# A change to a kernel

A Trainium2 kernel in raw Bass. Each change is traced through the code before it is run; then its result is given, and at the end why.

## The inputs

From the reference program:

~~~python
D_MODEL = 1024
BATCH = 1
SEQ = 1024
DEPTH = 2
DEC_BATCH = 8
DEC_SEQ = 16
PAST_LEN = 1024
CHUNK = 64
N_A = DEPTH // 2
N_B = DEPTH - N_A
HGRN_EXPAND = 128
A_WIDTH = D_MODEL
A_HEADS = A_WIDTH // HGRN_EXPAND
A_DK = HGRN_EXPAND
A_DV = A_WIDTH // A_HEADS
B_HEADS = 16
Q_LORA = 512
KV_LORA = 256
NOPE_DIM = 128
ROPE_DIM = 64
B_DV = 128
B_WIDTH = B_HEADS * B_DV
Q_BLOCK = 128
ROPE_BASE = 10000.0
EPS = 1e-6
NEG_INF = -1e30
ATTN_SCALE = (NOPE_DIM + ROPE_DIM) ** -0.5
ALPHA = (2 * DEPTH) ** 0.25
BETA = (8 * DEPTH) ** -0.25
kernel_name = 'hybrid_hgrn2_mla_yoco_stream_step'
_drawn_inputs = setup_inputs
def setup_inputs(seed: int = 0) -> dict:
    key = jax.random.key(seed)
    ks = jax.random.split(key, 20)
    nrm = lambda k, shp, s: jax.random.normal(k, shp, jnp.float32) * s
    return {
        'x_prompt': nrm(ks[0], (BATCH, SEQ, D_MODEL), 1.0),
        'x_sample': nrm(ks[1], (DEC_BATCH, DEC_SEQ, D_MODEL), 1.0),
        'state_hgrn': nrm(ks[2], (N_A, DEC_BATCH, A_HEADS, A_DK, A_DV), 0.5),
        'cache_ckv': nrm(ks[3], (DEC_BATCH, PAST_LEN, KV_LORA), 1.0),
        'cache_krope': nrm(ks[4], (DEC_BATCH, PAST_LEN, ROPE_DIM), 1.0),
        'w_in_a': nrm(ks[5], (N_A, D_MODEL, 4 * A_WIDTH), D_MODEL ** -0.5),
        'lb_gamma': nrm(ks[6], (N_A + 1, A_WIDTH), 0.1),
        'a_norm_g': 1.0 + nrm(ks[7], (N_A, A_DV), 0.02),
        'w_out_a': nrm(ks[8], (N_A, A_WIDTH, D_MODEL), BETA * A_WIDTH ** -0.5),
        'w_dkv': nrm(ks[9], (D_MODEL, KV_LORA + ROPE_DIM), D_MODEL ** -0.5),
        'kv_norm_g': 1.0 + nrm(ks[10], (KV_LORA,), 0.02),
        'w_uk': nrm(ks[11], (KV_LORA, B_HEADS, NOPE_DIM), KV_LORA ** -0.5),
        'w_uv': nrm(ks[12], (KV_LORA, B_HEADS, B_DV), KV_LORA ** -0.5),
        'w_in_b': nrm(ks[13], (N_B, D_MODEL, Q_LORA + B_WIDTH), D_MODEL ** -0.5),
        'q_norm_g': 1.0 + nrm(ks[14], (N_B, Q_LORA), 0.02),
        'w_uq': nrm(ks[15], (N_B, Q_LORA, B_HEADS * (NOPE_DIM + ROPE_DIM)), Q_LORA ** -0.5),
        'w_out_b': nrm(ks[16], (N_B, B_WIDTH, D_MODEL), BETA * B_WIDTH ** -0.5),
        'ln_g': 1.0 + nrm(ks[17], (DEPTH, D_MODEL), 0.02),
        'ln_b': nrm(ks[18], (DEPTH, D_MODEL), 0.02),
    }
def setup_inputs(seed=0):
    import zlib
    import numpy as np
    out = dict(_drawn_inputs(seed))
    spreads = {}
    factors = {'cache_ckv': 5.324,
     'cache_krope': 8.0,
     'a_norm_g': 8.0,
     'kv_norm_g': 2.73,
     'w_uk': 3.165,
     'q_norm_g': 8.0,
     'w_uq': 2.881}
    for name, (base, spread) in spreads.items():
        noise = np.random.default_rng([zlib.crc32(name.encode()), seed]).standard_normal(out[name].shape)
        drawn = base * np.exp(spread * noise) if base else spread * noise
        out[name] = jnp.asarray(drawn.astype(out[name].dtype))
    for name, factor in factors.items():
        out[name] = (out[name] * factor).astype(out[name].dtype)
    return out
~~~

## The kernel

This version passes the check below. Parts that the changes do not touch are left out, as marked.

~~~python
from contextlib import ExitStack
import numpy as np
import concourse.bass as bass
from concourse import mybir
F32 = mybir.dt.float32
F32R = mybir.dt.float32r
I32 = mybir.dt.int32
ACT = mybir.ActivationFunctionType
ALU = mybir.AluOpType
AX = mybir.AxisListType
P = 128
D = 1024
KD = D // P
SEQ, NSEQ, SLEN, PAST = 1024, 8, 16, 1024
T = SEQ + NSEQ * SLEN
NT = T // P
NPB = SEQ // P
TG = 384
NTG = T // TG
CH = 64
NCH = SEQ // CH
AH = 8
HEADS, QL, KVL, RD, NOPE, DV = 16, 512, 256, 64, 128, 128
# ... lines 24 to 28 left out
BANK = 512
# ... lines 30 to 68 left out
    def sb(self, name, shape, dt=F32):
        return self.ctx.enter_context(self.nc.sbuf_tensor(name, [P] + list(shape), dt))
# ... lines 71 to 75 left out
def round_high(nc, high, x):
    return nc.scalar.activation(high, x, ACT.Identity)
def round_low(nc, low, x, high):
    return nc.vector.tensor_tensor(low, x, high.bitcast(F32), ALU.subtract)
def product(nc, out, left, right, first, last):
    (lh, ll), (rh, rl) = left, right
    nc.tensor.matmul(out, ll, rh, start=first, stop=False)
    nc.tensor.matmul(out, lh, rl, start=False, stop=False)
    return nc.tensor.matmul(out, lh, rh, start=False, stop=last)
GLA_STEPS = ["V0", "V1", "K0", "C0", "S0", "O0", "SI", "K1", "C1", "S1", "OT0", "O1",
             "SO", "SS0", "OT1", "SS1", "SOT"]
def phase_mixer_a(nc, k, x_all):
# ... lines 88 to 90 left out
    with ExitStack() as ctx:
# ... lines 92 to 236 left out
        def _(pe):
# ... lines 238 to 241 left out
            def step(i, h):
# ... lines 243 to 276 left out
                elif s in ("O0", "O1"):
# ... lines 278 to 281 left out
                    for j in range(4):
                        b = 4 * n + j
                        mm = nc.tensor.matmul(out(j), sct[:, j], vn[:, b], start=True, stop=b == 0)
                        if b:
                            mm = nc.tensor.matmul(out(j), blk(qex, b), st[:, b], start=False, stop=True)
                elif s in ("OT0", "OT1", "SOT"):
                    n = ["OT0", "OT1", "SOT"].index(s)
                    pe.wait_ge(on_ready, h * 3 + (n - 2))
                    for j in range(4 if n < 2 else 1):
                        mm = tr(bank, j, on[:, j])
                elif s == "SI":
                    tr(bank, 0, blk(vt, NPB))
                    tr(bank, 1, blk(kdec, NPB))
                    mm = nc.tensor.matmul(out(2), blk(kin, NPB), blk(qin, NPB), start=True, stop=True)
                elif s == "SO":
# ... lines 297 to 300 left out
                    for i in range(NSEQ):
                        mm = nc.tensor.matmul(out(0), qdiag[:, i], sts[:, i], start=False, stop=i == NSEQ - 1)
                else:
                    n = int(s[2])
                    mm = nc.tensor.matmul(out(0, 4), kd8[:], flat(vexp[:, 4 * n:4 * n + 4]), start=True, stop=True)
# ... lines 306 to 317 left out
            def body(h, proj, gla):
# ... lines 319 to 323 left out
                for c in range(4):
# ... lines 325 to 329 left out
                    for tg in range(NTG):
# ... lines 331 to 333 left out
                        for kt in range(KD):
                            cols = slice(tg * TG, (tg + 1) * TG)
                            mm = product(nc, pj[:, c % 2, tg, 0:TG],
# ... lines 337 to 461 left out
        def _(dve):
# ... lines 463 to 485 left out
            def body(h, proj, gla):
# ... lines 487 to 491 left out
                def scores(n):
                    dve.wait_ge(zeroed, 5)
                    dve.wait_ge(pe_did[f"C{n}"], h)
                    nc.vector.copy_predicated(flat(sct[:]), mask_p[:], bank(f"C{n}")).then_inc(out_of[f"C{n}"], 1)
                def states(n):
# ... lines 497 to 501 left out
                    for j in range(4):
# ... lines 503 to 507 left out
                        else:
                            dve.wait_ge(state_step, h * NPB + (c - NPB))
                            last = nc.vector.scalar_tensor_tensor(out=to, in0=st[:, c], scalar=decay_b[:, c:c + 1], in1=cs, op0=ALU.mult, op1=ALU.add)
# ... lines 511 to 522 left out
                def normed(n):
                    w = 4 if n < 2 else 1
                    dve.wait_ge(rs_step, h * 6 + (2 * n - 4))
                    nc.vector.tensor_tensor(on[:, 0:w], osb[:, 0:w], rs[:, 0:w].rearrange("p (a o) -> p a o", o=1).broadcast_to([P, w, P]), ALU.mult).then_inc(on_ready, 1)
                def gated(s, n):
# ... lines 528 to 531 left out
                    cols = slice(4 * P * n, 4 * P * n + w)
                    nc.vector.scalar_tensor_tensor(out=og[:, cols], in0=bank(s)[:, 0:w], scalar=ang[:, 0:1], in1=sg[:, cols], op0=ALU.mult, op1=ALU.mult).then_inc(out_of[s], 1)
                def sample_states(n):
                    dve.wait_ge(pe_did[f"SS{n}"], h)
                    for j in range(4):
                        i = 4 * n + j
                        last = nc.vector.scalar_tensor_tensor(out=sts[:, i], in0=sts[:, i], scalar=decay[:, NCH + i:NCH + i + 1], in1=bank(f"SS{n}")[:, j * P:(j + 1) * P], op0=ALU.mult, op1=ALU.add)
# ... lines 539 to 568 left out
                if proj:
# ... lines 570 to 576 left out
                    for b, o, n, w in ((bp, zp, NCH, CH), (bs, zs, NSEQ, SLEN)):
                        last = nc.vector.tensor_tensor(o, b, b[:, :, w // 2:w // 2 + 1].broadcast_to([P, n, w]), ALU.subtract)
                    for b, o, n, w in ((bp, ep, NCH, CH), (bs, es, NSEQ, SLEN)):
                        last = nc.vector.tensor_tensor(o, b[:, :, w - 1:w].broadcast_to([P, n, w]), b, ALU.subtract)
# ... lines 581 to 621 left out
def phase_output(nc, k, name, nk, w, gated, residual, ln, turn, store):
    with ExitStack() as ctx:
# ... lines 624 to 641 left out
        py = m.ps(n + "_py", [2, 2, BANK])
# ... lines 643 to 694 left out
        def _(pe):
# ... lines 696 to 702 left out
            def body(t, par, ge1, ge2):
# ... lines 704 to 707 left out
                for kt in range(nk):
# ... lines 709 to 711 left out
                    for half in range(2):
                        cols = slice(half * BANK, (half + 1) * BANK)
# ... lines 714 to 763 left out
        def _(dve):
# ... lines 765 to 767 left out
            def turned_low(t, par):
                dve.wait_ge(th_done, t + 1)
                at = k.act_h[:, :, tile_cols(t)]
# ... lines 771 to 814 left out
def phase_latents(nc, k):
# ... lines 816 to 818 left out
    with ExitStack() as ctx:
# ... lines 820 to 918 left out
        def _(act):
# ... lines 920 to 922 left out
            def turned_high(t):
                par, cols = t % 2, slice(t * P, (t + 1) * P)
# ... lines 925 to 930 left out
            for t in tiles:
# ... lines 932 to 936 left out
                nc.scalar.activation(sq[:, 0:KVL], pkv[:, par, 0:KVL], ACT.Square, accum_out=ms[:, 0:1]).then_inc(ms_done, 1)
                act.wait_ge(ms_done, 2 * t + 1)
                nc.scalar.activation(sq[:], pq[:, par], ACT.Square, accum_out=ms[:, 1:2]).then_inc(ms_done, 1)
# ... lines 940 to 943 left out
        def _(dve):
            for i in range(KD):
                dve.wait_ge(wh_ready, i + 1)
                round_low(nc, w_l[:, i], w_raw[:, i % 2], w_h[:, i]).then_inc(wl_ready, 1)
            dve.wait_ge(const_loaded, 64)
            def turned_low(t):
                par, cols = t % 2, slice(t * P, (t + 1) * P)
                if t < NPB:
                    dve.wait_ge(th_k, t + 1)
                    round_low(nc, k.ct_l[:, :, cols], pc[:, par, 0, 0:2 * P].rearrange("p (a q) -> p a q", a=2), k.ct_h[:, :, cols])
                    round_low(nc, k.kr_l[:, cols], pc[:, par, 0, 2 * P:3 * P], k.kr_h[:, cols]).then_inc(tl_k, 1)
                dve.wait_ge(th_q, t + 1)
                round_low(nc, k.cq_l[:, :, cols], pc[:, par, 1].rearrange("p (a q) -> p a q", a=4), k.cq_h[:, :, cols]).then_inc(tl_q, 1)
            for t in tiles:
# ... lines 958 to 966 left out
                nc.vector.tensor_tensor(rt[:, 0], x, both(cos), ALU.mult).then_inc(rope_step, 1)
                nc.vector.tensor_tensor(rt[:, 1], x, both(sin), ALU.mult).then_inc(rope_step, 1)
                dve.wait_ge(rope_step, 2 * t + 2)
                for copy in range(2):
                    nc.vector.tensor_tensor(krn[:, par, copy, 0:half], rt[:, 0, 0], rt[:, 1, 1], ALU.subtract)
                    last = nc.vector.tensor_tensor(krn[:, par, copy, half:], rt[:, 1, 0], rt[:, 0, 1], ALU.add)
                last.then_inc(kr_ready, 1)
                dve.wait_ge(rs_step, 3 * t + 3)
                nc.vector.scalar_tensor_tensor(out=cn[:, par], in0=pkv[:, par, 0:KVL], scalar=rs[:, 0:1], in1=kvg[:], op0=ALU.mult, op1=ALU.mult).then_inc(c_ready, 1)
                nc.vector.scalar_tensor_tensor(out=cqn[:, par], in0=pq[:, par], scalar=rs[:, 1:2], in1=qg[:], op0=ALU.mult, op1=ALU.mult).then_inc(q_ready, 1)
# ... lines 977 to 979 left out
def phase_gates(nc, k):
    d = k.d
    w_in = d["w_in_b"][0].rearrange("(a p) e -> p a e", p=P)
    with ExitStack() as ctx:
# ... lines 984 to 988 left out
        pj = m.ps("g_pj", [2, 3, BANK])
        w_loaded = [m.sem(f"g_w_loaded{i}") for i in range(2)]
        stored = [m.sem(f"g_stored{i}") for i in range(2)]
        wh_ready, wl_ready, proj_done, sigmoid_done, out_done = (m.sem("g_" + s) for s in "wh_ready wl_ready proj_done sigmoid_done out_done".split())
# ... lines 993 to 1002 left out
        def _(sp):
            def body(h, par, later):
                if later:
                    sp.wait_ge(wl_ready, h - 1)
                cols = bass.ds(h * P + QL, P)
                sp.dma_start(w_raw[:, par], w_in[:, :, cols]).then_inc(w_loaded[par], 16)
# ... lines 1009 to 1019 left out
        def _(pe):
            def body(h, par, later):
# ... lines 1022 to 1024 left out
                for tg in range(NTG):
                    cols = slice(tg * TG, (tg + 1) * TG)
                    for kt in range(KD):
                        mm = product(nc, pj[:, par, tg, 0:TG], (w_h[:, par, kt], w_l[:, par, kt]),
                                     (k.act_h[:, kt, cols], k.act_l[:, kt, cols]), kt == 0, kt == KD - 1)
                mm.then_inc(proj_done, 1)
            tiles(pe, body)
        @block.scalar
        def _(act):
            def high(h, par, later):
# ... lines 1035 to 1037 left out
                round_high(nc, w_h[:, par], w_raw[:, par]).then_inc(wh_ready, 1)
# ... lines 1039 to 1057 left out
        def _(dve):
            def low(h, par):
                dve.wait_ge(wh_ready, h + 1)
                round_low(nc, w_l[:, par], w_raw[:, par], w_h[:, par]).then_inc(wl_ready, 1)
            def silu(h, par):
                dve.wait_ge(sigmoid_done, h + 1)
                nc.vector.tensor_tensor(wide(sg[:, par]), pj[:, par, :, 0:TG], wide(sg[:, par]), ALU.mult).then_inc(out_done, 1)
# ... lines 1065 to 1074 left out
QB = SEQ // P
GQ = 2 * P
ORDER = [(0, 0), (1, 3), (0, 1), (1, 2), (1, 1), (0, 2), (1, 0), (0, 3)]
NG = len(ORDER)
STAGE = 4 * 2 * QD + 4 * GQ
UNITS = 2 * NG
def unit(u):
    return u // 4 * 2 + u % 2, u // 2 % 2
def place_of(u):
    G, half = unit(u)
    e, g = ORDER[G]
    return e, 2 * g + half, g
TSTEPS = [(u, i, min(4, 2 * place_of(u)[2] + 2 - i)) for u in range(UNITS)
          for i in range(1 - unit(u)[1], 2 * place_of(u)[2] + 2, 4)]
PROJ = ["QA0", "QA1", "QA2", "QB0", "R0", "R1", "R2", "QB1", "QB2", "UT", "KA0", "KA1", "KB0", "KB1",
        "V0", "V1", "QL", "V2", "V3"]
READS = ["QA0", "QA1", "QA2", "QB0", "R0", "QB1", "R1", "QB2", "UT", "KA0", "R2", "KA1", "KB0", "KB1",
         "V0", "V1", "QL", "V2", "V3"]
PROJ_BANK = [i % 8 for i in range(12)] + [4, 5, 6, 7, 4, 5, 6]
NP = len(PROJ)
# ... lines 1095 to 1100 stand in the diff
WPARTS = len(PIECES)
def phase_heads(nc, k):
    d = k.d
    with ExitStack() as ctx:
        m = Core(nc, ctx)
        OUK, OUV, WW = 4 * 2 * QD, 4 * 2 * QD + 2 * GQ, STAGE
        w_raw = k.stage
        w_h = m.sb("h_w_h", [WW], F32R)
        w_l = m.sb("h_w_l", [WW], F32R)
        qn_h, qn_l = m.sb("h_qn_h", [2, T], F32R), m.sb("h_qn_l", [2, T], F32R)
# ... lines 1111 to 1117 stand in the diff
        cos, sin = m.sb("h_cos", [T]), m.sb("h_sin", [T])
        gate = m.sb("h_gate", [2, GQ])
        ukt = m.sb("h_ukt", [2, KVL])
# ... lines 1121 to 1131 stand in the diff
        block = ctx.enter_context(nc.Block())
        uq = lambda x: x[:, 0:OUK].rearrange("p (a e) -> p a e", a=4)
        uk = lambda x: x[:, OUK:OUV].rearrange("p (a e) -> p a e", a=2)
        uv = lambda x: x[:, OUV:WW].rearrange("p (a e) -> p a e", a=2)
        def view(x, n):
            return x[:, 0, 0:n] if n <= BANK else x[:, :, 0:n // 2]
        def scores_of(u):
            slot = 2 * (u % 2)
# ... lines 1140 to 1147 stand in the diff
            return x[:, sum(PIECES[:i]):sum(PIECES[:i + 1])]
        flat_p = p[:].rearrange("p a b -> p (a b)")
        def rope_part(tg, i, n=1):
            at = (tg % 2) * 4 * TG + i * TG
            return flat_p[:, at:at + n * TG]
        def rope_sums(tg):
            return rope_part(tg, 2, 2)[0:RD].rearrange("p (a b) -> p a b", a=2)
        def pairs(eng, body):
# ... lines 1156 to 1160 left out
        def _(sp):
            def load_w(pr, first):
                if not first:
                    sp.wait_ge(S["wl_ready"], pr * WPARTS)
                    sp.wait_ge(S["proj_done"], pr * NP + (STEP["UT"] + 1 - NP))
                for e in range(2):
                    for at, col, w in ((e * NOPE, 0, NOPE), (2 * NOPE + e * RD, NOPE, RD)):
                        sp.dma_start(uq(w_raw)[:, :, at:at + w], d["w_uq"][0].rearrange("(a p) e -> p a e", p=P)[:, :, bass.ds(pr * (2 * QD) + (e * QD + col), w)]).then_inc(S["uq_loaded"], 16)
                for dst, src in ((uk, "w_uk"), (uv, "w_uv")):
                    sp.dma_start(dst(w_raw), d[src].rearrange("(a p) h n -> p a (h n)", p=P)[:, :, bass.ds(pr * GQ, GQ)]).then_inc(S["ukv_loaded"], 16)
            def rows(x, pr, e):
                return d[x].rearrange("(r e) p t -> r e p t", e=2)[bass.ds(pr, 1), e].rearrange("o p t -> p (o t)")
            def load_gate(pr, g, first):
# ... lines 1174 to 1176 left out
                sp.dma_start(gate[:, g % 2], rows("scratch_gate", pr, e)[:, GQ * qg:GQ * qg + GQ]).then_inc(gate_loaded[g % 2], 16)
            def body(pr, first, last):
                load_gate(pr, 0, first)
                load_gate(pr, 1, first)
                sp.wait_ge(S["proj_out"], pr * NP + NP)
                sp.dma_start(d["scratch_ql"][bass.ds(pr, 1)].rearrange("o p t -> p (o t)"), flat(qlat[:])).then_inc(S["ql_stored"], 16)
                sp.dma_start(d["scratch_qr"][bass.ds(pr, 1)].rearrange("o p t -> p (o t)"), flat(qr[0:RD])).then_inc(S["qr_stored"], 16)
# ... lines 1184 to 1188 left out
                for g in range(NG):
                    sp.wait_ge(S["o_out"], pr * 8 + g + 1)
                    e, qg = ORDER[g]
                    sp.dma_start(rows("scratch_og", pr, e)[:, GQ * qg:GQ * qg + GQ], gate[:, g % 2]).then_inc(og_stored[g % 2], 16)
                    if g + 2 < NG:
# ... lines 1194 to 1198 left out
            sp.wait_ge(S["ql_stored"], 16 * PAIRS)
            sp.wait_ge(S["qr_stored"], 16 * PAIRS)
            for s in og_stored:
                sp.wait_ge(s, 64 * PAIRS)
        @block.gpsimd
        def _(pool):
            def body(pr, first, last):
                for tg in range(NTG):
                    pool.wait_ge(S["rope_step"], pr * 3 + tg + 1)
                    for e in range(2):
# ... lines 1209 to 1214 stand in the diff
            def W(v, a, c):
                return v(w_h)[:, a, c], v(w_l)[:, a, c]
            def proj(pr, s, first):
                i, b = STEP[s], PROJ_BANK[STEP[s]]
                earlier = [j for j in range(i) if PROJ_BANK[j] == b]
                if s == "QA0":
                    pe.wait_ge(S["wl_ready"], pr * WPARTS + 4)
                if s == "UT":
                    pe.wait_ge(S["wl_ready"], pr * WPARTS + WPARTS)
                if earlier:
                    pe.wait_ge(S["proj_out"], pr * NP + earlier[-1] + 1)
# ... lines 1226 to 1232 stand in the diff
                if s == "QL":
                    pe.wait_ge(S["qs_ready"], pr * 2 + 2)
                    for j in range(4):
                        e, a = j // 2, j % 2
                        mm = nc.tensor.matmul(bank[:, b, j * P:j * P + P], ukt[:, e, a * P:a * P + P], qs[:, e], start=True, stop=True)
                elif s[0] in "QR":
                    tg = int(s[-1])
                    cols = slice(tg * TG, tg * TG + TG)
                    for a in range(4):
# ... lines 1242 to 1246 left out
                        mm = product(nc, bank[:, b, 0:TG], left, (k.cq_h[:, a, cols], k.cq_l[:, a, cols]), a == 0, a == 3)
                elif s == "UT":
                    for j in range(4):
                        e, a = j // 2, j % 2
                        mm = nc.tensor.transpose(bank[:, b, j * P:j * P + P], uk(w_raw)[:, a, e * P:e * P + P], k.ident[:])
                elif s[0] == "K":
                    o, cols = P * (s[1] == "B"), slice(BANK * int(s[2]), BANK * int(s[2]) + BANK)
                    for a in range(2):
                        mm = product(nc, bank[:, b], W(uk, a, slice(o, o + P)), (k.ct_h[:, a, cols], k.ct_l[:, a, cols]), a == 0, a == 1)
                else:
                    for j in range(2):
                        cols = slice((2 * int(s[1]) + j) * P, (2 * int(s[1]) + j) * P + P)
                        for a in range(2):
                            mm = product(nc, bank[:, b, j * GQ:j * GQ + GQ], (k.ct_h[:, a, cols], k.ct_l[:, a, cols]), W(uv, a, slice(0, GQ)), a == 0, a == 1)
                mm.then_inc(S["proj_done"], 1)
            def scores(pr, u):
                e, qb, g = place_of(u)
                if u < 2:
                    pe.wait_ge(S["proj_out"], pr * NP + STEP[("KA1", "KB1")[u]] + 1)
                    pe.wait_ge(S["rq_out"], pr * 3 + (1, 3)[u])
                else:
                    pe.wait_ge(S["exp_done"], pr * UNITS + u - 1)
                q = slice(qb * P, qb * P + P)
                n = max(GQ, P * (qb + 1))
                w = n if n <= BANK else n // 2
                for c in range(n // w):
                    out, kc = bank[:, 2 * (u % 2) + c, 0:w], slice(c * w, c * w + w)
                    product(nc, out, (qn_h[:, e, q], qn_l[:, e, q]), (kt_h[:, e, kc], kt_l[:, e, kc]), True, False)
                    nc.tensor.matmul(out, rq[:, e, q], k.kr_l[:, kc], start=False, stop=False)
                    mm = nc.tensor.matmul(out, rq[:, e, q], k.kr_h[:, kc], start=False, stop=True)
                mm.then_inc(S["s_done"], 1)
            def turn(pr, u):
                e, qb, g = place_of(u)
                pe.wait_ge(S["p_ready"], pr * UNITS + u + 1)
# ... lines 1281 to 1305 stand in the diff
            for s in PROJ[:NE]:
# ... lines 1307 to 1318 stand in the diff
                        for s in EARLY[u]:
                            proj(pr + 1, s, False)
                    turn(pr, u)
                values(pr, NG - 2)
                if not last:
                    for s in EARLY[UNITS]:
                        proj(pr + 1, s, False)
                values(pr, NG - 1)
            pairs(pe, body)
        @block.scalar
        def _(act):
            def split(pr, i):
                if i == 0:
                    act.wait_ge(S["uq_loaded"], pr * 64 + 64)
                    if not (isinstance(pr, int) and pr == 0):
                        act.wait_ge(S["proj_done"], pr * NP)
                if i == 4:
                    act.wait_ge(S["ukv_loaded"], pr * 32 + 32)
                round_high(nc, piece(w_h, i), piece(w_raw, i)).then_inc(S["wh_ready"], 1)
            def proj(pr, s, first):
                i, b = STEP[s], bank[:, PROJ_BANK[STEP[s]]]
                if s[0] == "R":
                    tg = int(s[1])
                    act.wait_ge(S["rope_sum"], pr * 3 + tg + 1)
                    if tg == 2:
                        if not first:
                            act.wait_ge(S["qr_stored"], pr * 16)
                        nc.scalar.copy(qr[0:RD], rope_sums(tg)[:, :, SEQ - 2 * TG:TG])
                    nc.scalar.activation(rq[0:RD, :, tg * TG:tg * TG + TG], rope_sums(tg), ACT.Identity, scale=SCALE).then_inc(S["rq_high"], 1)
                    return
                act.wait_ge(S["proj_done"], pr * NP + i + 1)
                if s == "UT":
                    nc.scalar.copy(flat(ukt[:]), b).then_inc(S["proj_high"], 1)
                elif s == "QL":
                    if not first:
                        act.wait_ge(S["ql_stored"], pr * 16)
                    nc.scalar.copy(flat(qlat[:]), b).then_inc(S["proj_high"], 1)
                elif s[0] == "Q":
                    e, tg = "AB".index(s[1]), int(s[2])
                    if tg == 2:
                        nc.scalar.copy(qs[:, e], b[:, SEQ - 2 * TG:TG]).then_inc(S["qs_ready"], 1)
                    nc.scalar.activation(qn_h[:, e, tg * TG:tg * TG + TG], b[:, 0:TG], ACT.Identity, scale=SCALE).then_inc(S["proj_high"], 1)
                elif s[0] == "K":
                    e, c = "AB".index(s[1]), int(s[2])
                    round_high(nc, kt_h[:, e, c * BANK:(c + 1) * BANK], b).then_inc(S["proj_high"], 1)
                else:
                    c = int(s[1])
# ... lines 1366 to 1377 stand in the diff
                        continue
                    act.wait_ge(S["t_done"], pr * len(TSTEPS) + i + 1)
                    G, half = unit(u)
# ... lines 1381 to 1387 stand in the diff
                nc.scalar.activation(x[:, 0, 0:P], k.ident[:], ACT.Identity, scale=0.0).then_inc(S["zeroed"], 1)
            for s in PROJ[:NE]:
# ... lines 1390 to 1410 stand in the diff
                    for s in EARLY[UNITS]:
                        proj(pr + 1, s, False)
            pairs(act, body)
        @block.vector
        def _(dve):
            def split(pr, i):
                dve.wait_ge(S["wh_ready"], pr * WPARTS + i + 1)
                round_low(nc, piece(w_l, i), piece(w_raw, i), piece(w_h, i)).then_inc(S["wl_ready"], 1)
            def rope(pr, tg):
                i = STEP[f"R{tg}"]
                dve.wait_ge(S["proj_done"], pr * NP + i + 1)
                x = bank[:, PROJ_BANK[i], 0:TG]
                cols = slice(tg * TG, tg * TG + TG)
                nc.vector.tensor_tensor(rope_part(tg, 0), x, cos[:, cols], ALU.mult)
                for a, b in ((0, 32), (32, 0), (64, 96), (96, 64)):
                    last = nc.vector.tensor_tensor(rope_part(tg, 1)[b:b + 32], x[a:a + 32], sin[a:a + 32, cols], ALU.mult)
                last.then_inc(S["rope_step"], 1)
                dve.wait_ge(S["rope_step"], pr * 3 + tg + 1)
                dve.sem_inc(S["proj_out"], 1)
# ... lines 1430 to 1433 left out
            def scaled_low(out, x, high):
                return nc.vector.scalar_tensor_tensor(out=out, in0=x, scalar=SCALE, in1=high.bitcast(F32), op0=ALU.mult, op1=ALU.subtract)
            def proj(pr, s):
                i, b = STEP[s], bank[:, PROJ_BANK[STEP[s]]]
                dve.wait_ge(S["proj_high"], pr * HIGHS + HIGH_COUNT[s])
                if s in ("UT", "QL"):
                    dve.sem_inc(S["proj_out"], 1)
                elif s[0] == "Q":
                    e, tg = "AB".index(s[1]), int(s[2])
                    at = (slice(None), e, slice(tg * TG, tg * TG + TG))
                    scaled_low(qn_l[at], b[:, 0:TG], qn_h[at]).then_inc(S["proj_out"], 1)
                elif s[0] == "K":
                    e, c = "AB".index(s[1]), int(s[2])
                    at = (slice(None), e, slice(c * BANK, (c + 1) * BANK))
                    round_low(nc, kt_l[at], b, kt_h[at]).then_inc(S["proj_out"], 1)
                else:
                    c = int(s[1])
                    round_low(nc, flat(v_l[:, 2 * c:2 * c + 2]), b, flat(v_h[:, 2 * c:2 * c + 2])).then_inc(S["proj_out"], 1)
            def largest(pr, u):
                dve.wait_ge(S["s_done"], pr * UNITS + u + 1)
                n = P * (place_of(u)[1] + 1)
# ... lines 1455 to 1466 stand in the diff
                        continue
# ... lines 1468 to 1478 stand in the diff
                proj(0, s)
            dve.wait_ge(S["table_loaded"], 32)
            def body(pr, first, last):
                rope(pr, 0)
                rope(pr, 1)
                rope_low(pr, 0)
                dve.wait_ge(S["rq_out"], pr * 3 + 1)
                rope(pr, 2)
                for s in READS[NE + 1:]:
# ... lines 1488 to 1504 stand in the diff
                        for s in EARLY[u]:
                            proj(pr + 1, s)
                    turned(pr, u)
                    if 5 <= u < 5 + WPARTS and not last:
                        split(pr + 1, u - 5)
                gated(pr, NG - 2)
                if not last:
                    for s in EARLY[UNITS]:
                        proj(pr + 1, s)
                gated(pr, NG - 1)
            pairs(dve, body)
KB = PAST // P
KS = PAST + SLEN
KC = 352
KPAD = 3 * KC
QS = HEADS * SLEN
TURNS = ["W1", "W4", "W2", "W3", "K0", "K1", "K2", "K3", "K4", "K5", "K6", "W0"]
BEFORE = TURNS[:4]
NKT = 7
NCP = 3
def phase_samples(nc, k):
    d = k.d
    with ExitStack() as ctx:
# ... lines 1528 to 1538 left out
        pt_h, pt_l = m.sb("s_pt_h", [KB + 1, QS], F32R), m.sb("s_pt_l", [KB + 1, QS], F32R)
        olat = m.sb("s_olat", [2, HEADS, P])
        uv = flat(ql_raw[:].rearrange("p h a t -> p h (a t)")).rearrange("p (a e) -> p a e", a=2)
        gate = m.sb("s_gate", [HEADS, P])
        mx = m.sb("s_mx", [2, 1])
        rsum = m.sb("s_rsum", [2, 1])
        bank = m.ps("s_ps", [8, BANK])
        names = ("q_loaded uv_loaded zeroed qh_ready ql_ready s_done masked max_done exp_done inv_done p_ready t_done t_high t_out "
                 "o_done o_out ch_ready cl_ready uv_done uv_out og_stored").split()
        S = {n: m.sem("s_" + n) for n in names}
# ... lines 1549 to 1555 left out
        def turn_number(i, x):
            if isinstance(i, int):
                n = NKT + sum(len(turns(j)) for j in range(i)) + (turns(i).index(x) if i < NSEQ else BEFORE.index(x))
                return n, 6 + n % 2
            at = NKT + len(turns(0)) - len(TURNS) + TURNS.index(x)
            return i * len(TURNS) + at, 6 + at % 2
# ... lines 1562 to 1572 left out
        def _(sp):
            sp.wait_ge(S["zeroed"], 4)
            def body(i, par, first, last):
# ... lines 1576 to 1579 left out
                if first:
                    sp.wait_ge(k.cache_loaded, 16)
                    sp.sem_inc(c_loaded[0], 16)
# ... lines 1583 to 1596 left out
            sp.dma_start(gate[:], d["scratch_gate"][:, :, SEQ:T].rearrange("h p t -> p h t")).then_inc(S["uv_loaded"], 16)
            for j in range(4):
                sp.wait_ge(S["uv_out"], j + 1)
                sp.dma_start(d["scratch_og"][4 * j:4 * j + 4, :, SEQ:T].rearrange("h p t -> p h t"), gate[:, 4 * j:4 * j + 4]).then_inc(S["og_stored"], 16)
            sp.wait_ge(S["og_stored"], 64)
        @block.gpsimd
        def _(pool):
            for x in (c_raw[0][:, KB], c_raw[1][:, KB], flat(kr_raw[:, 0, KB:KB + 1].rearrange("p o a b -> p o (a b)")), flat(kr_raw[:, 1, KB:KB + 1].rearrange("p o a b -> p o (a b)"))):
                nc.gpsimd.memset(x, 0.0).then_inc(S["zeroed"], 1)
            for x in (ct_h[:, :, :, KS:], ct_l[:, :, :, KS:], kt_h[:, :, KS:], kt_l[:, :, KS:], pt_h[:, KB], pt_l[:, KB]):
                nc.gpsimd.memset(x.bitcast(F32), 0.0).then_inc(S["zeroed"], 1)
        @block.tensor
        def _(pe):
            def turn_bank(n, at):
                if not (isinstance(n, int) and n < 2):
                    pe.wait_ge(S["t_out"], n - 1)
                return bank[:, at]
            def turn_keys(j, n, at, par):
                b = turn_bank(n, at)
                what, a, s0, w = step_of_keys(j)
                if what == "new":
                    for x in range(2):
                        nc.tensor.transpose(b[:, x * P:x * P + P], c_raw[par][:, KB, x * P:x * P + P], k.ident[:])
                    mm = nc.tensor.transpose(b[:, 2 * P:3 * P], kr_raw[:, par, KB].rearrange("p a b -> p (a b)"), k.ident[:])
                else:
                    for x in range(w):
                        src = c_raw[par][:, s0 + x, a * P:a * P + P] if what == "c" else kr_raw[:, par, s0 + x].rearrange("p a b -> p (a b)")
                        mm = nc.tensor.transpose(b[:, x * P:x * P + P], src, k.ident[:])
                mm.then_inc(S["t_done"], 1)
            def turn_weights(j, i, n, at):
                b = turn_bank(n, at)
                pe.wait_ge(S["p_ready"], i * 2 + (1 if j < 2 else 2))
                if j < 4:
                    for x in range(4):
                        s = (4 * (j % 2) + x) * P
                        mm = nc.tensor.transpose(b[:, x * P:x * P + P], p[:, j // 2, s:s + P], k.ident[:])
                else:
                    for x in range(2):
                        mm = nc.tensor.transpose(b[0:SLEN, x * P:x * P + P], p[:, x, PAST:KS], k.ident[:])
                mm.then_inc(S["t_done"], 1)
            def turn(x, i, par):
                if isinstance(i, int) and i < NSEQ and x not in turns(i):
                    return
                n, at = turn_number(i, x)
                if x[0] == "K":
# ... lines 1642 to 1645 left out
                    turn_keys(int(x[1]), n, at, 1 - par)
                else:
                    j = int(x[1])
                    turn_weights(j, i if j == 0 else i - 1, n, at)
            def scores(i, par, qt, beside):
                q = slice(qt * P, qt * P + P)
                for n, c in enumerate((1, 2, 0) if qt == 0 else (0, 1, 2)):
                    if qt == 0 and c == 0 and not (isinstance(i, int) and i < 2):
                        pe.wait_ge(S["o_out"], i - 1)
                    out, kc = bank[:, 3 * qt + c, 0:KC], slice(c * KC, (c + 1) * KC)
                    for a in range(2):
                        product(nc, out, (q_h[:, par, a, q], q_l[:, par, a, q]), (ct_h[:, par, a, kc], ct_l[:, par, a, kc]), a == 0, False)
                    nc.tensor.matmul(out, rq[:, par, q], kt_l[:, par, kc], start=False, stop=False)
                    mm = nc.tensor.matmul(out, rq[:, par, q], kt_h[:, par, kc], start=False, stop=True)
                    if n == 2:
                        mm.then_inc(S["s_done"], 1)
                    if beside[n]:
                        turn(beside[n], i, par)
            def values(i, par, beside):
                if isinstance(i, int):
                    pe.wait_ge(S["t_out"], turn_number(i + 1, "W3")[0] + 1)
                else:
                    pe.wait_ge(S["t_out"], i * len(TURNS) + (turn_number(1, "W3")[0] + 1))
                pe.wait_ge(S["cl_ready"], i * NCP + NCP)
                pe.wait_ge(S["exp_done"], i * 2 + 3 if not (isinstance(i, int) and i == NSEQ - 1) else 2 * NSEQ)
                for n in range(6):
                    a = n // 3
                    for s in range(n % 3 * 3, n % 3 * 3 + 3):
                        mm = product(nc, bank[:, 0, a * QS:a * QS + QS], (c_h[:, par, s, a * P:a * P + P], c_l[:, par, s, a * P:a * P + P]),
# ... lines 1675 to 1711 left out
            for h in range(HEADS):
                for a in range(2):
                    mm = nc.tensor.matmul(bank[:, h // 4, h % 4 * P:h % 4 * P + P], uv[:, a, h * DV:h * DV + DV], olat[:, a, h], start=a == 0, stop=a == 1)
# ... lines 1715 to 1719 left out
        def _(act):
            def q_high(i, par):
                if not (isinstance(i, int) and i < 2):
                    act.wait_ge(S["s_done"], i * 2 - 2)
                cols = step_columns(i)
# ... lines 1725 to 1738 left out
            def high(x, i, par):
                if isinstance(i, int) and i < NSEQ and x not in turns(i):
                    return
                n, at = turn_number(i, x)
# ... lines 1743 to 1763 left out
            def exp(i, qt):
                act.wait_ge(S["max_done"], i * 2 + qt + 1)
                if qt == 0 and not (isinstance(i, int) and i == 0):
                    act.wait_ge(S["t_done"], turn_number(i, "W4")[0] + 1)
                elif qt == 1 and not (isinstance(i, int) and i == 0):
                    act.wait_ge(S["t_done"], turn_number(i, "W3")[0] + 1)
                nc.scalar.activation(p[:, qt].rearrange("p (a b) -> p a b", a=3), bank[:, 3 * qt:3 * qt + 3, 0:KC], ACT.Exp,
                                     bias=mx[:, qt], accum_out=rsum[:, qt]).then_inc(S["exp_done"], 1)
            def normed(i, qt):
                act.wait_ge(S["inv_done"], i * 2 + qt + 1)
                nc.scalar.activation(p[:, qt], p[:, qt], ACT.Identity, scale=rsum[:, qt]).then_inc(S["p_ready"], 1)
# ... lines 1775 to 1813 left out
        def _(dve):
            def scaled_low(out, x, high):
                return nc.vector.scalar_tensor_tensor(out=out, in0=x, scalar=SCALE, in1=high.bitcast(F32), op0=ALU.mult, op1=ALU.subtract)
            def q_low(i, par):
                dve.wait_ge(S["qh_ready"], i + 1)
                cols = step_columns(i)
# ... lines 1820 to 1824 left out
            def keys_low(j, n, at, par):
# ... lines 1826 to 1831 left out
                else:
                    cols = slice(s0 * P, (s0 + w) * P)
# ... lines 1834 to 1836 left out
            def low(x, i, par):
                if isinstance(i, int) and i < NSEQ and x not in turns(i):
                    return
                n, at = turn_number(i, x)
# ... lines 1841 to 1855 left out
            def largest(i, qt):
                dve.wait_ge(S["s_done"], i * 2 + qt + 1)
                nc.vector.memset(bank[:, 3 * qt + 2, KS - 2 * KC:KC], MASKED).then_inc(S["masked"], 1)
                dve.wait_ge(S["masked"], i * 2 + qt + 1)
                if not (isinstance(i, int) and i == 0):
                    dve.wait_ge(S["exp_done"], i * 2 - 1 + qt)
                nc.vector.tensor_reduce(mx[:, qt], bank[:, 3 * qt:3 * qt + 3, 0:KC], AX.XY, ALU.max, negate=True).then_inc(S["max_done"], 1)
            def inverted(i, qt):
                dve.wait_ge(S["exp_done"], i * 2 + qt + 1)
                nc.vector.reciprocal(rsum[:, qt], rsum[:, qt]).then_inc(S["inv_done"], 1)
# ... lines 1866 to 1916 left out
    with nc.sbuf_tensor("ident", [P, P], F32) as k.ident:
# ... lines 1918 to 1951 left out
~~~

## The check

Each version is built for the chip and then run in the instruction-level simulator with its race detector on. The run must end, and the outputs must be finite and agree with the reference within bounds. A version can fail by a data race, a semaphore race, a deadlock, NaN or inf, wrong values, a read of memory that it has not written, or a refusal by the build. The simulator fills memory that was never written with NaN and refuses most reads of bytes that still belong to an earlier tile.

## Change 1, to the kernel above

~~~diff
--- before.py
+++ after.py
@@ -1095,6 +1095,8 @@
 HIGH_COUNT = {s: sum(x[0] != "R" for x in PROJ[:i + 1]) for i, s in enumerate(PROJ)}
 HIGHS = HIGH_COUNT[PROJ[-1]]
 STEP = {name: i for i, name in enumerate(PROJ)}
+PB = 4
+TB = 3
 EARLY = {14: ["QA0"], 15: ["QA1"], 16: ["QA2", "QB0"]}
 NE = 4
 PIECES = [2 * QD] * 4 + [2 * GQ] * 2
@@ -1111,7 +1113,7 @@
         rq = m.sb("h_rq", [2, T], F32R)
         kt_h, kt_l = m.sb("h_kt_h", [2, SEQ], F32R), m.sb("h_kt_l", [2, SEQ], F32R)
         v_h, v_l = m.sb("h_v_h", [QB, GQ], F32R), m.sb("h_v_l", [QB, GQ], F32R)
-        p = m.sb("h_p", [3, SEQ])
+        p = m.sb("h_p", [PB, SEQ])
         PLACES = [max(2 * g + 2 for i, (e, g) in enumerate(ORDER) if i % 2 == slot) for slot in range(2)]
         pt_h = [m.sb(f"h_pt_h{i}", [n, GQ], F32R) for i, n in enumerate(PLACES)]
         pt_l = [m.sb(f"h_pt_l{i}", [n, GQ], F32R) for i, n in enumerate(PLACES)]
@@ -1121,11 +1123,11 @@
         qs = m.sb("h_qs", [2, P])
         qlat = m.sb("h_qlat", [4, P])
         qr = m.sb("h_qr", [2, P])
-        mx = m.sb("h_mx", [3, 1])
-        rsum = m.sb("h_rsum", [3, 1])
+        mx = m.sb("h_mx", [PB, 1])
+        rsum = m.sb("h_rsum", [PB, 1])
         bank = m.ps("h_ps", [8, BANK])
         names = ("uq_loaded ukv_loaded zeroed wh_ready wl_ready table_loaded proj_done proj_high proj_out rope_step rope_sum rq_high rq_out s_done masked max_done "
-                 "exp_done inv_done p_ready t_done t_high t_out pv_done o_out ql_stored qr_stored qs_ready").split()
+                 "exp_done inv_done scale_go p_ready t_done t_high t_out pv_done o_out ql_stored qr_stored qs_ready").split()
         S = {n: m.sem("h_" + n) for n in names}
         gate_loaded = [m.sem(f"h_gate_loaded{i}") for i in range(2)]
         og_stored = [m.sem(f"h_og_stored{i}") for i in range(2)]
@@ -1140,8 +1142,10 @@
             return view(bank[:, slot:slot + 2], P * (place_of(u)[1] + 1))
         def weights_of(u):
             n = P * (place_of(u)[1] + 1)
-            x = p[:, u % 3, 0:n]
+            x = p[:, u % PB, 0:n]
             return x if n <= BANK else x.rearrange("p (a b) -> p a b", a=2)
+        def value_out(G):
+            return bank[:, 7, G % 2 * GQ:G % 2 * GQ + GQ]
         def last_turn(u):
             return max(i for i, (uu, _, _) in enumerate(TSTEPS) if uu == u) + 1
         def piece(x, i):
@@ -1209,6 +1213,10 @@
                         rows = slice(e * RD, (e + 1) * RD)
                         done = nc.gpsimd.tensor_tensor(rope_sums(tg)[:, e], rope_part(tg, 0)[rows], rope_part(tg, 1)[rows], ALU.add)
                     done.then_inc(S["rope_sum"], 1)
+                for u in range(UNITS):
+                    pool.wait_ge(S["inv_done"], pr * UNITS + u + 1)
+                    pool.sem_inc(S["scale_go"], 1)
+                    nc.gpsimd.tensor_scalar(weights_of(u), weights_of(u), rsum[:, u % PB], None, ALU.mult).then_inc(S["p_ready"], 1)
             pairs(pool, body)
         @block.tensor
         def _(pe):
@@ -1226,7 +1234,7 @@
                 elif not first:
                     if b < 4:
                         pe.wait_ge(S["exp_done"], pr * UNITS - 1 + b // 2)
-                    elif b < 6:
+                    elif b < 7:
                         pe.wait_ge(S["t_out"], pr * len(TSTEPS))
                     else:
                         pe.wait_ge(S["o_out"], pr * NG)
@@ -1281,25 +1289,25 @@
                 for i, (uu, place, w) in enumerate(TSTEPS):
                     if uu != u:
                         continue
-                    if i >= 2:
-                        pe.wait_ge(S["t_out"], pr * len(TSTEPS) + i - 1)
+                    if i >= TB:
+                        pe.wait_ge(S["t_out"], pr * len(TSTEPS) + i - TB + 1)
                     else:
-                        pe.wait_ge(S["proj_out"], pr * NP + STEP[("QL", "V2")[i]] + 1)
+                        pe.wait_ge(S["proj_out"], pr * NP + STEP[("QL", "V2", "V3")[i]] + 1)
                     for j in range(w):
                         key = 2 * g + 1 - (place + j)
-                        mm = nc.tensor.transpose(bank[:, 4 + i % 2, j * P:j * P + P], p[:, u % 3, key * P:(key + 1) * P], k.ident[:])
+                        mm = nc.tensor.transpose(bank[:, 4 + i % TB, j * P:j * P + P], p[:, u % PB, key * P:(key + 1) * P], k.ident[:])
                     mm.then_inc(S["t_done"], 1)
             def values(pr, G):
                 e, g = ORDER[G]
                 pe.wait_ge(S["t_out"], pr * len(TSTEPS) + last_turn(G // 2 * 4 + 2 + G % 2))
                 if G == 0:
                     pe.wait_ge(S["proj_out"], pr * NP + NP)
-                if G >= 2:
-                    pe.wait_ge(S["o_out"], pr * NG + G - 1)
+                else:
+                    pe.wait_ge(S["o_out"], pr * NG + G)
                 nb = 2 * (g + 1)
                 for i in range(nb):
                     b, cols = nb - 1 - i, slice(e * P, e * P + P)
-                    mm = product(nc, bank[:, 6 + G % 2, 0:GQ], (v_h[:, b, cols], v_l[:, b, cols]),
+                    mm = product(nc, value_out(G), (v_h[:, b, cols], v_l[:, b, cols]),
                                  (pt_h[G % 2][:, i], pt_l[G % 2][:, i]), i == 0, i == nb - 1)
                 mm.then_inc(S["pv_done"], 1)
             pe.wait_ge(S["zeroed"], 4)
@@ -1307,12 +1315,13 @@
                 proj(0, s, True)
             def body(pr, first, last):
                 for s in PROJ[NE:]:
-                    if s in ("V0", "V1"):
-                        scores(pr, int(s[1]))
+                    if s in ("V1", "QL"):
+                        scores(pr, ("V1", "QL").index(s))
                     proj(pr, s, first)
+                scores(pr, 2)
                 for u in range(UNITS):
-                    if u + 2 < UNITS:
-                        scores(pr, u + 2)
+                    if u + 3 < UNITS:
+                        scores(pr, u + 3)
                     if u >= 4 and u % 4 < 2:
                         values(pr, u // 4 * 2 - 2 + u % 2)
                     if u in EARLY and not last:
@@ -1366,12 +1375,9 @@
                     round_high(nc, flat(v_h[:, 2 * c:2 * c + 2]), b).then_inc(S["proj_high"], 1)
             def exp(pr, u):
                 act.wait_ge(S["max_done"], pr * UNITS + u + 1)
-                if u >= 3:
-                    act.wait_ge(S["t_done"], pr * len(TSTEPS) + last_turn(u - 3))
-                nc.scalar.activation(weights_of(u), scores_of(u), ACT.Exp, bias=mx[:, u % 3], accum_out=rsum[:, u % 3]).then_inc(S["exp_done"], 1)
-            def normed(pr, u):
-                act.wait_ge(S["inv_done"], pr * UNITS + u + 1)
-                nc.scalar.activation(weights_of(u), weights_of(u), ACT.Identity, scale=rsum[:, u % 3]).then_inc(S["p_ready"], 1)
+                if u >= PB:
+                    act.wait_ge(S["t_done"], pr * len(TSTEPS) + last_turn(u - PB))
+                nc.scalar.activation(weights_of(u), scores_of(u), ACT.Exp, bias=mx[:, u % PB], accum_out=rsum[:, u % PB]).then_inc(S["exp_done"], 1)
             def turned(pr, u):
                 for i, (uu, place, w) in enumerate(TSTEPS):
                     if uu != u:
@@ -1381,7 +1387,7 @@
                     if half == 0 and G >= 2 and place == 1:
                         act.wait_ge(S["pv_done"], pr * NG + G - 1)
                     q = slice(half * P, half * P + P)
-                    round_high(nc, pt_h[G % 2][:, place:place + w, q], bank[:, 4 + i % 2, 0:w * P].rearrange("p (a q) -> p a q", a=w)).then_inc(S["t_high"], 1)
+                    round_high(nc, pt_h[G % 2][:, place:place + w, q], bank[:, 4 + i % TB, 0:w * P].rearrange("p (a q) -> p a q", a=w)).then_inc(S["t_high"], 1)
             for i in range(WPARTS):
                 split(0, i)
             for x in (pt_h[0], pt_h[1], pt_l[0], pt_l[1]):
@@ -1390,21 +1396,19 @@
                 proj(0, s, True)
             def body(pr, first, last):
                 for s in READS[NE:]:
-                    if s == "V0":
+                    if s == "V1":
                         exp(pr, 0)
-                    if s == "V1":
-                        normed(pr, 0)
+                    if s == "QL":
                         exp(pr, 1)
                     proj(pr, s, first)
+                exp(pr, 2)
                 for u in range(UNITS):
-                    if u + 1 < UNITS:
-                        normed(pr, u + 1)
                     if u in EARLY and not last:
                         for s in EARLY[u]:
                             proj(pr + 1, s, False)
                     turned(pr, u)
-                    if u + 2 < UNITS:
-                        exp(pr, u + 2)
+                    if u + 3 < UNITS:
+                        exp(pr, u + 3)
                     if 5 <= u < 5 + WPARTS and not last:
                         split(pr + 1, u - 5)
                 if not last:
@@ -1455,12 +1459,12 @@
                 b, end = (0, n) if n <= BANK else (1, n // 2)
                 nc.vector.memset(bank[0:CH, 2 * (u % 2) + b, end - CH:end], MASKED).then_inc(S["masked"], 1)
                 dve.wait_ge(S["masked"], pr * UNITS + u + 1)
-                if u >= 3:
-                    dve.wait_ge(S["exp_done"], pr * UNITS + u - 2)
-                nc.vector.tensor_reduce(mx[:, u % 3], scores_of(u), AX.X if n <= BANK else AX.XY, ALU.max, negate=True).then_inc(S["max_done"], 1)
+                if u >= PB:
+                    dve.wait_ge(S["exp_done"], pr * UNITS + u - PB + 1)
+                nc.vector.tensor_reduce(mx[:, u % PB], scores_of(u), AX.X if n <= BANK else AX.XY, ALU.max, negate=True).then_inc(S["max_done"], 1)
             def inverted(pr, u):
                 dve.wait_ge(S["exp_done"], pr * UNITS + u + 1)
-                nc.vector.reciprocal(rsum[:, u % 3], rsum[:, u % 3]).then_inc(S["inv_done"], 1)
+                nc.vector.reciprocal(rsum[:, u % PB], rsum[:, u % PB]).then_inc(S["inv_done"], 1)
             def turned(pr, u):
                 for i, (uu, place, w) in enumerate(TSTEPS):
                     if uu != u:
@@ -1468,11 +1472,11 @@
                     dve.wait_ge(S["t_high"], pr * len(TSTEPS) + i + 1)
                     G, half = unit(u)
                     at = (slice(None), slice(place, place + w), slice(half * P, half * P + P))
-                    round_low(nc, pt_l[G % 2][at], bank[:, 4 + i % 2, 0:w * P].rearrange("p (a q) -> p a q", a=w), pt_h[G % 2][at]).then_inc(S["t_out"], 1)
+                    round_low(nc, pt_l[G % 2][at], bank[:, 4 + i % TB, 0:w * P].rearrange("p (a q) -> p a q", a=w), pt_h[G % 2][at]).then_inc(S["t_out"], 1)
             def gated(pr, G):
                 dve.wait_ge(S["pv_done"], pr * NG + G + 1)
                 dve.wait_ge(gate_loaded[G % 2], pr * 64 + 16 * (G // 2) + 16)
-                nc.vector.tensor_tensor(gate[:, G % 2], bank[:, 6 + G % 2, 0:GQ], gate[:, G % 2], ALU.mult).then_inc(S["o_out"], 1)
+                nc.vector.tensor_tensor(gate[:, G % 2], value_out(G), gate[:, G % 2], ALU.mult).then_inc(S["o_out"], 1)
             for i in range(WPARTS):
                 split(0, i)
             for s in PROJ[:NE]:
@@ -1488,17 +1492,19 @@
                     if s[0] == "R":
                         rope_low(pr, int(s[1]))
                         continue
-                    if s == "V0":
+                    if s == "V1":
                         largest(pr, 0)
-                    if s == "V1":
+                    if s == "QL":
                         inverted(pr, 0)
                         largest(pr, 1)
                     proj(pr, s)
+                inverted(pr, 1)
+                largest(pr, 2)
                 for u in range(UNITS):
-                    if u + 1 < UNITS:
-                        inverted(pr, u + 1)
                     if u + 2 < UNITS:
-                        largest(pr, u + 2)
+                        inverted(pr, u + 2)
+                    if u + 3 < UNITS:
+                        largest(pr, u + 3)
                     if u >= 4 and u % 4 < 2:
                         gated(pr, u // 4 * 2 - 2 + u % 2)
                     if u in EARLY and not last:
~~~

### Trace

1. The diff, in order.
- Constants: `PB = 4`, `TB = 3`.
- `p` grows from [3, SEQ] to [4, SEQ]; `mx` and `rsum` grow to [PB, 1].
- A new semaphore `scale_go` is added.
- `weights_of` indexes `u % PB`. A new `value_out(G)` puts both value halves in bank 7.
- Pool gains a loop over units that scales `p` and increments `p_ready`.
- PE `proj`: banks 4 to 6 wait on `t_out`, and only bank 7 waits on `o_out`.
- `turn` rotates over banks 4, 5, 6. `values` goes to bank 7 with a wait on `o_out`.
- PE scores run three units ahead; `scores(0)` and `scores(1)` move to before V1 and QL.
- ACT: `normed` is removed, `exp` moves and runs three ahead, and its `t_done` wait uses PB.
- DVE: `largest` runs three ahead, `inverted` two ahead, and `turned` and `gated` follow the new banks.

2. Space. `p` grows by 4096 B. With QD = 192, the printed heads tiles in bytes are: w_h and w_l 20480, qn 18432, rq 9216, kt 16384, v 16384, p 16384, pt 24576 (places 4 and 8), cos/sin 9216, gate 2048, ukt 2048, qs 1024, qlat 2048, qr 1024, mx and rsum 32. The sum is 139296. Shapes inferred for the persistent tensors add stage 10240, cq 36864, ct 16384, kr 8192 and ident 512, giving 211488. The Trainium skill gives about 208 KiB usable, so about 1,300 B remain. The allocations of the persistent tensors other than ident are in left-out lines, so the total cannot be settled. The printed lines do not overflow, but this is a real exposure.

3. New Pool instruction. `nc.gpsimd.tensor_scalar(weights_of(u), weights_of(u), rsum[:, u % PB], None, ALU.mult)` has an SBUF input and output and a [P, 1] scalar in SBUF. PSUM is barred to GpSimd by the Trainium skill's PSUM page, and no operand here is in PSUM. Before it, `inv_done >= pr*16+u+1` implies that the reciprocal is done, which waited for `exp_done`; so both `p` and `rsum` are complete. Each element is read and written in its own partition, so no core needs another core's output.

4. `scale_go` is incremented and never waited for. With no wait on it, there is no wait that a stray increment could meet.

5. Which waits went with `normed`? Its `inv_done` wait is now on Pool, and its `p_ready` increment is now Pool's only. Pool emits 16 per pair, and `turn` waits for `pr*16+u+1`, so the counts agree.

6. Reuse of `p` and `rsum`. Exp(4) writes slot 0 after `t_done >= last_turn(0)`; that transpose followed `p_ready` 1, hence Pool's read of `rsum[0]`. Exp(15) waits on unit 11 in the same way. For exp(pr+1, 0), `max_done` follows `s_done`, on a PE queue already past turn(15), which saw all 16 `p_ready`. `mx`: `largest(4)` waits for `exp_done >= 1`. `largest(pr+1, 3)` has no such wait, but DVE's own `inverted(pr, 15)` waited for all 16 exps.

7. Rope scratch lies in `flat_p` and reaches 8*384 = 3072 floats, so slots 0 to 2. Can exp(0) overwrite it? It writes columns 0 to 127. ACT has passed R2, which waits for the third `rope_sum`, so Pool has read them. Exp(1) writes 1024 to 1919, and `scores(1)` required `rq_out` 3, after the low parts. Exp(2) and exp(3) come later. In the next pair, `rope` writes after `proj_done` of R0, which PE issues after its last transpose; matmuls complete in program order by the TensorE page. Pool's three sums come before its unit loop, and the previous pair's loop has ended by the time PE passes turn(15).

8. Banks for the projections. PROJ_BANK gives KB0 4, KB1 5, V0 6, V1 7, QL 4, V2 5, V3 6. Transpose steps 0, 1, 2 wait for QL, V2 and V3, so banks 4, 5, 6 are free. Step 3 waits for `t_out` 1 and step i for i-2: the previous holder, step i-3, has been read by DVE, and by ACT through `t_high`. In the next pair R0, R1, R2 take 4, 5, 6 after all of `t_out`, and QB1 takes 7 after all of `o_out`.

9. Does `start=True` in one half of bank 7 harm the other half, or collide with its read? values(1) waits for `o_out >= 1`, gated(0)'s completion. values(7) waits for 7. values(0) waits for `proj_out` NP, so V1 has been read. Only one group is live in the bank at a time; the bit clearing touches nothing unread.

10. Scores banks. scores(0) uses 0 after KA1's count 12, so QB2 is out. scores(1) uses 2 and 3 after KB1's 14. scores(2) waits for exp 0, and scores(u+3) for exp u+1. Early QA0 at u = 14 needs `exp_done` 15, which covers unit 14 in bank 0; QA2 needs 16.

11. Start of a pair, for deadlock. PE: scores 0, V1, scores 1, QL, V2, V3, scores 2. DVE: largest 0, V1, inverted 0, largest 1, QL, V2, V3, inverted 1, largest 2. ACT: exp 0, V1, exp 1, QL, V2, V3, exp 2. Each wait names something earlier in another list: exp 0 needs largest 0; inverted 0 needs exp 0; largest 1 needs scores 1; scores 2 needs exp 0.

12. Loop. At u = 0 PE issues scores 3 (needs exp 1) and turn 0 (needs Pool 0). DVE does inverted 2 and largest 3, then turned 0. ACT does turned 0, exp 3. At u = 1, inverted 3 needs exp 3, which needs only largest 3 and turned 0's input. At u = 5 PE issues scores 8 (exp 6, issued by ACT at u = 3), values 1 (gated 0 at DVE's u = 4), turn 5. At u = 12, scores 15 needs exp 13, issued at u = 10. At u = 14, inverted 16 does not exist and early QA0 runs in the same place on three engines. At the end come values 6, QA2 and QB0, values 7, matched by gated 6, the two projections, gated 7. No cycle.

13. `pt` reuse: ACT's turned(4) waits for `pv_done` 1, and values(0) precedes turn(4) on PE. values(0) itself needs `t_out` through unit 2, already turned at u = 4. DVE's low writes follow `t_high`.

14. Early writes to `qn_h`: QA0 of the next pair writes after its `proj_done`, which follows scores(15), issued at u = 12. The look-ahead only moved that read earlier. The scaling arithmetic is the same fp32 multiply, so the values should agree.

15. Weighing. No ordering fault is found. The riskiest new access is Pool's in-place scaling of `p`, closed by `pool.wait_ge(S["inv_done"], pr * UNITS + u + 1)` before it and `p_ready` after it. The remaining doubt is space, with about 1.3 KiB left by a sum on inferred shapes. The forecast is that the version passes.

Verdict before the run: it passes the check (chance of passing: 82 in 100).

### Result

The version passed the check. It also gave the right result on a Trainium2 chip.

## Why change 1 passed

A near version failed with a data race:

~~~text
PsumBankConflict: PSUM bank conflict (core 0): DVE READ(h_ps) and the earlier PE WRITE(h_ps) both use PSUM bank 7, partitions 0-31, and nothing orders them: the earlier instruction is PE instruction #5440 and engine DVE is only synchronized with PE instructions through #5420.
Prior Instruction I-6101 :  PE Matmult out=[dt.float32@h_ps_set+3840:[[4096, 128], [1, 256]]] in=[dt.float32r@h_pt_h1_set+768:[[2048, 128], [1, 256]], dt.float32r@h_v_h_set+1152:[[2048, 128], [1, 128]]] start_tensor_calc=False stop_tensor_calc=False tile_size=(128, 128) tile_position=(0, 0) 
[cut]
~~~

From that version to this one:

~~~diff
--- before.py
+++ after.py
@@ -1303,6 +1303,6 @@
                 if G == 0:
                     pe.wait_ge(S["proj_out"], pr * NP + NP)
-                if G >= 2:
-                    pe.wait_ge(S["o_out"], pr * NG + G - 1)
+                else:
+                    pe.wait_ge(S["o_out"], pr * NG + G)
                 nb = 2 * (g + 1)
                 for i in range(nb):
~~~

The easiest break was bank 7. `value_out(G)` puts both value halves there, so while `gated` reads one half, PE may already be writing the other. The Trainium skill's PSUM page makes two engines in one bank and quadrant a collision even at disjoint columns, so separate halves protect nothing.

What orders them is `pe.wait_ge(S["o_out"], pr * NG + G)` for every G above 0: values(G) starts only after gated(G-1) has completed.

The near version had `if G >= 2:` with `G - 1`. values(1) then had no `o_out` wait. Its message fits values(1): +3840 is 7*512 + 256, the odd half of bank 7; `h_pt_h1` +768 is i = 3, `h_v_h` +1152 is b = 4, e = 1, hence nb = 8 and ORDER[1] = (1, 3). The DVE read is likely gated(0), which `pv_done` orders only behind values(0). If waits are not numbered, the gap agrees: 3 transposes of turn(4), 5 matmuls of scores(8) and 12 of values(1) take #5420 to #5440.

The kernel before the change used `bank[:, 6 + G % 2, 0:GQ]`, where `G - 1` was enough. The near version on a chip: not run.

The trace in hindsight. The forecast was right. Step 9 decided it: "values(1) waits for `o_out >= 1`, gated(0)'s completion", and 7 for values(7), are what the near version lacked. Step 15 ranked Pool's scaling of `p` as the riskiest access; the near run shows bank 7 was the closer edge, already closed in step 9. The sum in step 2 recounts to 139296 and 211488, leaving about 1,300 B, but rests on inferred shapes of persistent tensors; the build passing settles that doubt. It also settles that Pool's `tensor_scalar` is accepted, and the simulator run settles that the three-ahead order of steps 11 and 12 does not deadlock.

To carry over. When two PSUM outputs that alternated between banks are packed into one bank and quadrant, recount the writer's wait: it must cover the immediately previous reader, including at the first reuse, even though the columns are disjoint.
